# A change to a kernel

A Trainium2 kernel in Tile. Each change is traced through the code before it is run; then its result is given, and at the end why.

## The inputs

From the reference program:

~~~python
D_MODEL = 1024
BATCH = 1
SEQ = 512
DEPTH = 2
GRID_W = 64
CTX_LEN = 256
HEAD_DIM = 64
ATTN_W = D_MODEL // 2
N_Q_HEADS = ATTN_W // HEAD_DIM
N_KV_HEADS = max(1, N_Q_HEADS // 4)
GQA_GROUP = N_Q_HEADS // N_KV_HEADS
KV_W = N_KV_HEADS * HEAD_DIM
ROPE_AXIS_DIM = HEAD_DIM // 2
ROPE_THETA = 10000.0
Q_BLOCK = 128
FOURIER_W = D_MODEL // 4
FOURIER_GROUPS = 4
FOURIER_GROUP_DIM = FOURIER_W // FOURIER_GROUPS
HYENA_W = D_MODEL - ATTN_W - FOURIER_W
HYENA_BANDS = 16
HYENA_EMB = 1 + 2 * HYENA_BANDS
HYENA_FILTER_W = 64
HYENA_FAST_DECAY = 0.3
HYENA_SLOW_DECAY = 1.5
HYENA_TARGET = 1e-2
MIX_W = ATTN_W + FOURIER_W + HYENA_W
Q0 = 0
K0 = ATTN_W
V0 = K0 + KV_W
F0 = V0 + KV_W
H0 = F0 + FOURIER_W
IN_W = H0 + 3 * HYENA_W
D_FF = int(math.ceil(8 * D_MODEL / 3 / 128)) * 128
NORM_EPS = 1e-6
DEPTH_2 = 1
N_HEADS_DIL = D_MODEL // (2 * HEAD_DIM)
N_HEADS_NA = D_MODEL // (2 * HEAD_DIM)
WIDTH_DIL = N_HEADS_DIL * HEAD_DIM
WIDTH_NA = N_HEADS_NA * HEAD_DIM
NA_Q_ROWS = 4
def setup_inputs(seed=0):
    out = dict(first_inputs(seed))
    for name, value in second_inputs(seed + 1).items():
        if name != "x":
            out[name + "_2"] = value
    return out
def setup_inputs(seed=0):
    import zlib
    import numpy as np
    out = dict(_drawn_inputs(seed))
    spreads = {}
    factors = {'g_q': 8.0,
     'g_k': 8.0,
     'b_hy_conv': 7.871,
     'hy_b1': 2.955,
     'hy_fr1': 8.0,
     'hy_b2': 3.051,
     'hy_fr2': 8.0,
     'b_ffn_conv': 2.693,
     'g_out_dil_2': 3.976,
     'g_out_na_2': 4.962,
     'norm_ffn_g_2': 3.495,
     'b_group_2': 8.0,
     'b_router_2': 8.0,
     'norm_final_g_2': 2.915}
    for name, (base, spread) in spreads.items():
        noise = np.random.default_rng([zlib.crc32(name.encode()), seed]).standard_normal(out[name].shape)
        drawn = base * np.exp(spread * noise) if base else spread * noise
        out[name] = jnp.asarray(drawn.astype(out[name].dtype))
    for name, factor in factors.items():
        out[name] = (out[name] * factor).astype(out[name].dtype)
    return out
~~~

## The kernel

This version passes the check below. Parts that the changes do not touch are left out, as marked.

~~~python
import math
from collections import deque
from contextlib import contextmanager
import numpy as np
import concourse.bass as bass
import concourse.tile as tile
from concourse import mybir
F32 = mybir.dt.float32
F32R = mybir.dt.float32r
I32 = mybir.dt.int32
BF16 = mybir.dt.bfloat16
AF = mybir.ActivationFunctionType
# ... lines 13 to 33 left out
def consts():
# ... lines 35 to 44 left out
    for r in range(4):
        c_, s_ = trig(np.outer(4 * n128 + r, n128), 1024)
        hf.append(np.stack([c_, s_], 1))
        hi.append(np.stack([c_.T, s_.T], 1))
        c_, s_ = trig(np.outer(4 * n128 + r, n128), 512)
        tf.append(np.stack([s_, c_, -s_], 1))
# ... lines 51 to 68 left out
    for n in (512, 256):
# ... lines 70 to 77 left out
        zs.append(z[p])
        ds.append(dec[p].reshape(n // 128, 128, 256))
# ... lines 80 to 111 left out
class Vecs:
    def __init__(s):
        s.parts, s.off, s.n = [], {}, 0
    def add(s, name, a):
        a = np.asarray(a)
        if a.shape[0] < 128:
            a = np.concatenate([a, np.zeros((128 - a.shape[0],) + a.shape[1:], a.dtype)], 0)
        s.off[name] = (s.n, a.shape[1])
        s.parts.append(a)
        s.n += a.shape[1]
# ... lines 122 to 125 left out
def pack(I):
    I = {k: np.asarray(v) for k, v in I.items()}
# ... lines 128 to 158 left out
    for i in range(2):
        w = I["w_in"][i]
        win.append(np.concatenate([kchunk(w[:, 0:512], 512), kchunk(w[:, 512:768], 256), kchunk(w[:, 768:], 128)], 0))
# ... lines 162 to 201 left out
class FM:
    def __init__(s, K, nb, c=True, name="f"):
# ... lines 204 to 217 left out
    def part(s, p, kb, g):
        return s.xb(p, kb) if g == "x" else s.cb(p, kb)
    def mv(s, kb, g):
        return s.part(0, kb, g), s.part(1, kb, g)
# ... lines 222 to 225 left out
class Kern:
    def __init__(K, tc, A, off, out, dbg=None):
        K.tc, K.nc, K.A, K.off, K.out = tc, tc.nc, A, off, out
        K.dbg = dbg or {}
        K.n = 0
        K.bal = 0.0
        K.gate = None
        K.marks = []
    def pg(K, shape, dt, name):
        return K.pp.tile(shape, dt, tag="pg", name=name)
    def bank(K, shape, dt=F32, name="ps", tag="b"):
        return K.ps.tile(shape, dt, tag=tag, name=name, bufs=K.PS[tag])
    @contextmanager
    def psum(K, **tags):
        with K.tc.tile_pool(name="ps", bufs=1, space=PSUM, reuse_waits="tile") as K.ps:
            K.PS = tags
            yield
    def sm(K, shape, name, dt=F32, bufs=4):
        return K.sp.tile(shape, dt, tag=name, name=name, bufs=bufs)
    def t2(K, shape, name, dt=F32):
        return K.sq.tile(shape, dt, tag="t2", name=name, bufs=K.B_t2)
    def te(K, shape, name, dt=F32):
        return K.sq.tile(shape, dt, tag="te", name=name, bufs=K.B_te)
    def v(K, name, a=0, b=None):
        o, n = K.off[name]
        return K.cv[:, o + a:o + (n if b is None else b)]
    def phase(K, name):
        K.marks.append((name, K.nc.cur_bb.bb.instructions[-1].name))
# ... lines 254 to 260 left out
        K.lastmm = mm(out, st[1], mv[0], start=False, stop=stop)
    def wload(K, src, pg=None, off=None, pool=False):
        nc = K.nc
        raw = K.wp.tile([128, 1024], F32, tag="raw", name="raw", bufs=K.NRAW)
        if off is None:
            nc.sync.dma_start(raw, src)
        else:
            nc.gpsimd.indirect_dma_start(out=raw, out_offset=None, in_=src, in_offset=bass.IndirectOffsetOnAxis(ap=off, axis=0))
        if pg:
            hi, lo = pg([128, 1024], F32R, "whx"), pg([128, 1024], F32R, "wlx")
        else:
            hi = K.wp.tile([128, 1024], F32R, tag="whi", name="whi", bufs=K.NW)
            lo = K.wp.tile([128, 1024], F32R, tag="wlo", name="wlo", bufs=K.NW)
        nc.scalar.activation(hi, raw, AF.Copy)
        (nc.gpsimd if pool else nc.vector).tensor_tensor(lo, raw, hi.bitcast(F32), op=ALU.subtract)
# ... lines 276 to 279 left out
    def split(K, hi, lo, src, eng=None):
# ... lines 281 to 283 left out
    def rsqrt(K, v, n, mul, add, name="rs", bufs=4):
        nc = K.nc
        s = K.sm([128, n], name + "s", bufs=bufs)
        nc.vector.tensor_scalar(s, v, mul, add, op0=ALU.mult, op1=ALU.add)
# ... lines 288 to 293 left out
        K.cv = K.cp.tile([128, nv], F32, name="cv")
        nc.sync.dma_start(K.cv, A["cv"])
        K.ident = K.cp.tile([128, 128], F32, name="ident")
        nc.sync.dma_start(K.ident, A["ident"])
        K.identr = K.cp.tile([128, 128], F32R, name="identr")
        nc.vector.tensor_copy(K.identr, K.ident)
        K.nf = 0
        K.sgn = K.cp.tile([128, 19], F32, name="sgn")
        nc.sync.dma_start(K.sgn, A["sgn"])
        K.alt = K.cp.tile([128, 4, 4], F32R, name="alt")
        nc.vector.tensor_copy(K.alt.rearrange("p a b -> p (a b)"), K.sgn[:, 0:16])
        K.hyrn = [[None, None], [None, None]]
        K.hyk = [[None, None], [None, None]]
        K.hyq = [[None, None], [None, None]]
        K.cs = K.cp.tile([128, 8, 32], F32, name="cs")
# ... lines 309 to 311 left out
        K.mhalf = K.cp.tile([128, 16], F32, name="mhalf")
        nc.vector.memset(K.mhalf, -0.5)
        K.md = [[K.dp.tile([2, 1024], F32, name=f"md{i}{g}") if g in (2, 5) else None for g in range(6)] for i in range(2)]
        K.mc = [[None if g in (2, 5) else K.cp.tile([128, 8, 2], F32, name=f"mc{i}{g}") for g in range(6)] for i in range(2)]
        K.xd = K.dp.tile([768, 1024], F32, name="xd")
    def setup3(K):
        K.rope = K.cp.tile([128, 2, 4, 64], F32, name="rope")
# ... lines 319 to 323 left out
    def mod(K, i, groups, ahead=False, tag="m"):
        nc, A = K.nc, K.A
        for g in groups:
            ps = K.bank([128, 256], name="mps", tag=tag)
            for k in range(8):
                w = K.rm.tile([128, 1024], F32, tag="rawm", name="wm", bufs=K.NRM) if ahead else K.pg([128, 1024], F32, "wm")
                d = nc.sync.dma_start(w, A["wmod"][i, k * 128:k * 128 + 128, g * 1024:g * 1024 + 1024])
                if ahead:
# ... lines 332 to 362 left out
        K.nc.scalar.activation(junk, src, AF.Square, accum_out=ss)
    def to_h(K, xs, tb0, h, cols, dst=None):
# ... lines 365 to 370 left out
        for j, x in enumerate(xs):
            t = dst[j] if dst else K.pg([128, 1024], F32, "xn")
            nc.vector.tensor_scalar(t, x, r[:, j:j + 1], None, op0=ALU.mult)
            xn.append(t)
# ... lines 375 to 377 left out
        for kp in range(4):
            ps = K.bank([128, 2, 256], name="tps", tag="T")
            for q in range(2):
# ... lines 381 to 388 left out
                if B is None:
# ... lines 390 to 400 left out
    def gated(K, ins, gate=None):
        gate = gate or K.gate
        if gate is not None:
# ... lines 404 to 406 left out
    def ldr(K, shape, name, src, pg=None):
# ... lines 408 to 419 left out
    def butterfly(K, X, sg, names, pg=None):
        A, B = X
        pg = pg or K.pg
        Va = pg([128, 2, 2, 256], F32, names + "a")
        Vb = pg([128, 2, 2, 256], F32, names + "b")
        add, sub = ALU.add, ALU.subtract
# ... lines 426 to 433 left out
    def sums(K, P, names, pg=None):
        out = []
        for j in range(2):
# ... lines 437 to 439 left out
            out.append(t)
# ... lines 441 to 446 left out
        nc.vector.tensor_scalar(a, ps, b, fr, op0=ALU.add, op1=ALU.mult)
# ... lines 448 to 457 left out
    def whi(K, shape, dt, name):
        return K.wp.tile(shape, dt, tag="whi", name=name, bufs=K.NW)
    def wlo(K, shape, dt, name):
        return K.wp.tile(shape, dt, tag="wlo", name=name, bufs=K.NW)
    def filters(K):
# ... lines 463 to 472 left out
        for g in range(2):
            dec.append(K.pg([128, 1024], F32, f"dec{g}").rearrange("p (a b) -> p a b", a=4))
# ... lines 475 to 477 left out
        for p in range(2):
            nc.scalar.activation(hn[:, p, :, 0], hf[p][:, :, 1].bitcast(F32), AF.Copy, scale=-1.0)
            hf.append(hn[:, p])
        yield
        h2 = []
        for g in range(2):
# ... lines 484 to 489 left out
            h1 = K.t2([128, 512], "hh1")
            K.sin(h1[:m, :n], p1[:m, :n], K.v("hy_b1")[:m], K.v("hy_fr1")[:m])
            yield
# ... lines 493 to 496 left out
            h2.append(K.t2([128, 512], "hh2"))
            K.sin(h2[g][:m, :n], p2[:m, :n], K.v("hy_b2")[:m], K.v("hy_fr2")[:m])
            yield
        for i, g in ((0, 0), (0, 1), (1, 0)):
            r = slice(64 * i, 64 * i + 64)
            yield from K.filter(i, g, h2[g][r], w3[r], dec[g], hf)
    def filter(K, i, g, h2, w3, dec, hf):
# ... lines 504 to 508 left out
        for b in range(nb):
# ... lines 510 to 516 left out
            ab = K.t2([128, 2, 256], "hab")
# ... lines 518 to 526 left out
            kts.append(kt)
            yield
        for b in range(nb):
# ... lines 530 to 539 left out
            Fs.append(f)
            yield
        ae = K.te([128, 512], "altr")[:nb]
        nc.scalar.activation(ae, alt, AF.Copy)
        fin = K.bank([128, 24], name="fin")
        al, asum = fin[:, 0:16].rearrange("p (q c b) -> p c q b", q=2, c=2), fin[:, 16:18]
# ... lines 546 to 554 left out
        K.hyrn[i][g] = rn
# ... lines 556 to 559 left out
        K.hyq[i][g] = e
# ... lines 561 to 575 left out
        K.hyk[i][g] = kd
        for j, t in enumerate(V):
            nc.sync.dma_start(kd[j], t.rearrange("p a b c -> p (a b c)"))
        yield
    def dwconv(K, dst, ps, w, n):
        nc = K.nc
        nc.scalar.activation(dst, ps, AF.Identity, scale=w[1], bias=w[3])
        nc.vector.scalar_tensor_tensor(dst[:, 1:n], ps[:, 0:n - 1], w[0], dst[:, 1:n], op0=ALU.mult, op1=ALU.add)
        nc.vector.scalar_tensor_tensor(dst[:, 0:n - 1], ps[:, 1:n], w[2], dst[:, 0:n - 1], op0=ALU.mult, op1=ALU.add)
    def fm_prod(K, h, w, g, tag="b"):
        n = 512 if g == "x" else 256
        ps = K.bank([128, n], name="fps", tag=tag)
# ... lines 588 to 590 left out
    def mixer_in(K, i, pair, h, last):
# ... lines 592 to 595 left out
        T1 = K.t2([128, 2, 4, 64], "rt1")
        T2 = K.t2([128, 2, 4, 64], "rt2")
# ... lines 598 to 612 left out
        for p in range(3):
            pair(p)
            run(4)
            for tb in (2 * p, 2 * p + 1):
                if tb in tbs:
# ... lines 618 to 623 left out
                    side.extend(st[1:])
        wkv = [K.wk(K.wload(A["win"][i, 4 + j]), 256) for j in range(2)]
        kr = [K.te([128, 4, 2, 64], "krx"), K.te([128, 4, 2, 64], "krc")]
        for tb in range(6):
# ... lines 628 to 640 left out
            if tb == 3:
                side.extend(K.k_steps(i, q, kr[0], 0, T1, T2))
            if tb == 5:
                side.extend(K.k_steps(i, q, kr[1], 1, T1, T2))
        K.fd = K.dp.tile([6, 128, 1024], F32, name=f"fd{i}")
# ... lines 646 to 676 left out
        K.gate = K.lastmm
# ... lines 678 to 682 left out
        T, H = shape
# ... lines 684 to 691 left out
    def q_steps(K, i, q, ps, tb, T1, T2):
# ... lines 693 to 703 left out
        def s2():
            if tb < 4:
                z = K.t2([128, 1, 8, 64], "qz")
# ... lines 707 to 712 left out
        def s3():
            c0 = (tb % 4) * 128
            for hq in range(2):
                t = K.t2([128, 4, 2, 64], "qt", F32R)
# ... lines 717 to 728 left out
    def k_steps(K, i, q, x, c, T1, T2):
        nc = K.nc
        T = 2 if c else 4
# ... lines 732 to 739 left out
        def s2():
            if not c:
                z = K.t2([128, 4, 2, 64], "kz")
# ... lines 743 to 750 left out
        def s3(tb):
            t = K.t2([128, 2, 2, 2, 64], "kt", F32R)
# ... lines 753 to 788 left out
    def attn_unit(K, q, main, extra, vmain, vextra, dst, f32=False):
# ... lines 790 to 793 left out
        for j in range(2):
# ... lines 795 to 799 left out
            if bias is None:
# ... lines 801 to 805 left out
            E.append(e)
            sp.append(s)
# ... lines 808 to 818 left out
        for j in range(2):
            nc.scalar.activation(E[j], sp[j], AF.Exp, bias=nm[:, j:j + 1], scale=1.0 if main[j][3] is None else -1.0,
# ... lines 821 to 868 left out
        for b in range(nb):
            js = [j for j in range(2) if main[j][4] <= b < main[j][4] + main[j][0] // 128]
            c = slice(js[0] * 128, js[-1] * 128 + 128)
            for t in (hi, lo):
                mm.append((po[:, c], vmain[b], t[:, b, c], len(js)))
        if extra:
            for b in range(2):
                for p in range(2):
                    mm.append((po, vextra[b], xl[:, p, b], 2))
# ... lines 878 to 880 left out
        t = K.t2([64, 256], "pvl")
# ... lines 882 to 890 left out
    def attention(K, i, q, mixA, last):
# ... lines 892 to 894 left out
        def out(hi, lo):
            def dst(a, b):
                if b is None:
                    K.split(hi, lo, a)
                    return
                f = K.t2([128, 128], "pvf")
# ... lines 901 to 905 left out
        for qb in range(4 if last else 6):
            for hp in range(4):
# ... lines 908 to 917 left out
                yield
    def fourier(K, i, out, last, pg, t2):
# ... lines 920 to 923 left out
        wf = t2([128, 2, 256], "wf")
# ... lines 925 to 935 left out
        yield
        for g in (["x"] if last else ["x", "c"]):
            nb = 4 if g == "x" else 2
            ab = []
            for r in range(nb):
# ... lines 941 to 947 left out
                ab.append((tl[0][:, r % 2], tl[1][:, r % 2]))
                if r % 2:
                    yield
            for ob in range(2):
                P = {}
                for r0 in range(0, nb, 2):
# ... lines 954 to 963 left out
                    yield
                y = t2([128, 512], "foy")
                if g == "x":
                    e = t2([128, 2, 256], "foe")
                    nc.scalar.activation(e[:, 0, 0:128], P[2][:, 0:128], AF.Copy)
                    nc.scalar.activation(e[:, 1], P[3], AF.Copy)
                    ac = t2([128, 2, 256], "foac")
# ... lines 971 to 976 left out
                else:
                    m = 2.0 ** 0.5
                    y = y[:, 0:256]
                    e = t2([128, 128], "foe")
# ... lines 981 to 983 left out
                K.split(out.part(0, ob, g), out.part(1, ob, g), y)
                yield
    def hyena(K, i, out, last, pg, t2):
# ... lines 987 to 989 left out
        for gi, g in enumerate(["x"] if last else ["x", "c"]):
# ... lines 991 to 1002 left out
            for j in range(nb // 2):
                t = pg([128, 2, 2, 256], F32, f"kt{j}")
                K.gated(nc.sync.dma_start(t.rearrange("p a b c -> p (a b c)"), K.hyk[i][gi][j]))
                kt.append(t)
            ut = [pg([128, 4, 256], F32R, f"ut{z}") for z in range(2)]
            for r in range(nb):
# ... lines 1009 to 1012 left out
                if r % 2:
                    yield
            Sm = []
            for j in range(nb // 2):
                t = pg([128, 2, 2, 256], F32, f"us{j}")
                e = t2([128, 2, 256], "hue")
# ... lines 1019 to 1027 left out
                Sm.append(t)
                yield
            V = K.butterfly(Sm, 1, "uv", pg) if nb == 4 else Sm
            yield
            for v, k in zip(V, kt):
                m = pg([128, 2, 2, 256], F32, "um")
                for j in range(2):
# ... lines 1035 to 1038 left out
                    yield
# ... lines 1040 to 1051 left out
            yield
            for cb in range(2):
# ... lines 1054 to 1066 left out
                t = t2([128, 512], "hyt")[:, :n]
# ... lines 1068 to 1073 left out
                for r in range(nb):
# ... lines 1075 to 1085 left out
                    if r % 2:
                        yield
                nc.vector.tensor_tensor(t, t, x0[:, cb, 0:n], op=ALU.mult)
                K.split(out.part(0, cb, g), out.part(1, cb, g), t)
                yield
# ... lines 1091 to 1094 left out
    def down(K, y, tbs, items, first, tag="b"):
        nc = K.nc
        n = len(items)
        for tb in tbs:
# ... lines 1099 to 1113 left out
        xs = {}
        for tb in tbs:
# ... lines 1116 to 1118 left out
    def pair(K, i, w, p, y, xs, h, G, cols, last=False):
        nc = K.nc
        tb = (2 * p, 2 * p + 1)
# ... lines 1122 to 1135 left out
        K.to_h([xs[t] for t in tb], tb[0], h, cols, ys)
    def grows(K, i, w, last):
        return [K.mrow(i, 5 if w else 2, tb) for tb in ((0,) if last else (0, 4))]
    def ffn(K, i, pair, h, y, last, tail, filler):
# ... lines 1140 to 1144 left out
        def flush(pend):
            items = []
            for act, j0 in pend:
                for b in range(2):
                    w = K.wload(A["wdown"][i, j0 + b])
                    items.append(((lambda tb, act=act, b=b: act.st(b, tb)), w))
# ... lines 1151 to 1153 left out
        for j in range(NFF):
# ... lines 1155 to 1170 left out
            for g in gs:
                n = 512 if g == "x" else 256
                t = []
                for s in range(2):
# ... lines 1175 to 1177 left out
                    t.append(c)
                nc.scalar.activation(t[0], t[0], AF.Silu)
                nc.gpsimd.tensor_tensor(t[1], t[0], t[1], op=ALU.mult)
                K.split(act.part(0, j % 2, g), act.part(1, j % 2, g), t[1])
            if j % 2 == 1:
# ... lines 1183 to 1185 left out
                pend.append((act, j - 1))
        K.gate = K.lastmm
# ... lines 1188 to 1192 left out
    def layer(K, i):
        nc, A = K.nc, K.A
        last = i == 1
        K.share = 0.5 if last else 0.3
# ... lines 1197 to 1200 left out
        def wpool():
            return tc.tile_pool(name="wp", bufs=1)
        with wpool() as K.wp:
# ... lines 1204 to 1231 left out
            if i == 0:
                yd = K.dp.tile([6, 128, 1024], F32, name="yd")
                with K.psum(S=3, T=2, o=1, m=1, b=1):
# ... lines 1235 to 1237 left out
                    def outA(tb, hf):
                        def f():
                            if hf == 0:
                                K.ya = K.wp.tile([128, 1024], F32, tag="raw", name="ya", bufs=K.NRAW)
# ... lines 1242 to 1249 left out
                    for n, _ in enumerate(K.attention(i, q, mixA, last)):
                        if n % 4 < 2 and side:
                            side.popleft()()
                        if n % 4 == 3:
                            side.extend([outA(n // 4, hf) for hf in range(2)])
# ... lines 1255 to 1262 left out
        if i == 1:
            with tc.tile_pool(name="fx", bufs=1) as fx:
# ... lines 1265 to 1268 left out
                def side():
                    yield from K.fourier(i, mixF, last, fpg, ft2)
                    K.phase(f"hy{i}")
                    yield from K.hyena(i, mixH, last, fpg, ft2)
# ... lines 1273 to 1276 left out
        with wpool() as K.wp:
            if i == 0:
                with K.psum(b=7, m=1):
                    K.phase(f"hy{i}")
                    K.drive(K.fourier(i, mixF, last, K.pg, K.t2), K.hyena(i, mixH, last, K.pg, K.t2), 1)
# ... lines 1282 to 1306 left out
        K.xs = K.xload(tbs, i == 0)
        K.G = K.grows(i, 0, i == 1)
        K.down(y, tbs, [((lambda tb, b=b: (mixF if b < 2 else mixH).st(b % 2, tb)), ws[b]) for b in range(4)], False)
    def second(K, h):
        nc, A = K.nc, K.A
        y, xs, G = K.y, K.xs, K.G
        K.mf = [K.pg([128, 2, 512], F32, f"mf{b}") for b in range(4)]
        K.acc = [K.t2([128, 512], f"acc{b}") for b in range(2)]
        mix = FM(K, 8, False, "mix2")
        with K.psum(S=3, T=2, o=1, b=2):
# ... lines 1317 to 1319 left out
            for p in range(2):
                K.pair(1, 1, p, y, xs, h, G, (K.v("gm2"), None), True)
                for kb in (2 * p, 2 * p + 1):
# ... lines 1323 to 1325 left out
                    V.append(K.vsplit(ps))
# ... lines 1327 to 1332 left out
            for n in range(8):
                K.phase(f"head{n}")
                side = deque(K.head_steps(n + 1, h, T)) if n < 7 else deque()
                if n == 3:
                    vf = []
                    side.extend([(lambda j=j: K.vna(j, h, vf)) for j in range(4)])
                if n == 6:
                    side.extend([(lambda b=b: K.mix_split(mix, b)) for b in range(4)])
                if n == 7:
                    K.w2raw = []
                    for k in range(4):
                        t = K.pg([128, 1024], F32, "w2raw")
                        nc.sync.dma_start(t, A["wout2"][4 + k])
                        K.w2raw.append(t)
                    ro = K.branch_norm(0)
                    xs = {}
                    for half in range(2):
# ... lines 1350 to 1355 left out
                        side.extend([(lambda tb=tb, out=out: out(tb)) for tb in range(4)])
                        if half == 0:
                            side.extend([(lambda b=b: K.mix_split(mix, b)) for b in range(4, 7)])
# ... lines 1359 to 1361 left out
                if n == 3:
                    V = []
                    for kb in range(4):
# ... lines 1365 to 1367 left out
                        V.append(K.vsplit(ps))
# ... lines 1369 to 1371 left out
        ps = K.bank([128, 4], name="oss")
        for tb in range(4):
# ... lines 1374 to 1394 left out
    def vna(K, j, h, vf):
        w = K.wk(K.wload(K.A["win2"][20 + j]), 128)
        ps = K.fm_prod(h, w, "x")
# ... lines 1398 to 1401 left out
        vf.append(t)
# ... lines 1403 to 1406 left out
        K.nc.scalar.activation(hi, f, AF.Copy, scale=gain)
        K.nc.vector.scalar_tensor_tensor(lo, f, gain, hi.bitcast(F32), op0=ALU.mult, op1=ALU.subtract)
    def head_steps(K, n, h, T):
        nc, A = K.nc, K.A
        br, hp = divmod(n, 4)
        T[n] = [None] * 4
        def qk(s):
# ... lines 1414 to 1416 left out
            lo = K.px([128, 2, 512], F32R, "s2l") if s else K.t2([128, 512], "qlo", F32R)
# ... lines 1418 to 1433 left out
        def bias():
            bt = []
            for hh in range(2):
# ... lines 1437 to 1442 left out
                bt.append(b)
            T[n][3] = bt
        return [lambda: qk(0), lambda: qk(1), bias]
    def heads(K, n, T, V, side):
# ... lines 1447 to 1449 left out
        fb = K.mf[n // 2][:, n % 2]
        acc = K.acc[br]
        for qp in range(2):
            def tokv(ap):
                return K.perm(ap)[:, 32 * qp:32 * qp + 32, :] if br else ap[:, qp * 256:qp * 256 + 256]
            def locv(ap):
                return K.loc(ap) if br else ap
            for hh in range(2):
                main = []
                k0 = 0
                for j in range(2):
                    qb = 2 * qp + j
                    if br == 0:
                        m, kb, o = 512, 0, 384 - qb * 128
                    else:
                        m, kb, o = ((256, 0, 384), (384, 0, 0), (384, 1, 0), (256, 2, 640))[qb]
                        k0 = qp
                    main.append((m, KH[:, hh, kb * 128:kb * 128 + m], KL[:, hh, kb * 128:kb * 128 + m], bt[hh][:, o:o + m], kb - k0))
                nb = 4 if br == 0 else 3
                vst = [V[k0 + b][:, 2 * hp + hh].rearrange("p a b -> p (a b)") for b in range(nb)]
                def dst(a, b, hh=hh):
                    r = slice(64 * hh, 64 * hh + 64)
                    nc.vector.tensor_tensor(tokv(fb[r]), locv(a), locv(b), op=ALU.add)
                K.attn_unit([Q[:, hh, (2 * qp + j) * 128:(2 * qp + j) * 128 + 128] for j in range(2)], main, None, vst, None, dst)
                if side:
                    side.popleft()()
            f = tokv(fb)
            if hp == 0:
                nc.gpsimd.tensor_tensor(tokv(acc), f, f, op=ALU.mult)
            else:
                sq = K.t2([128, 256], "pvs")
                nc.gpsimd.tensor_tensor(locv(sq), f, f, op=ALU.mult)
                nc.gpsimd.tensor_tensor(tokv(acc), tokv(acc), locv(sq), op=ALU.add)
    def second_tail(K, mix, xs):
        nc, A = K.nc, K.A
        mo = K.pg([128, 512], F32, "moec")
        nc.sync.dma_start(mo, A["moec"])
        wr = K.pg([128, 8, 20], F32, "wrt")
        nc.sync.dma_start(wr.rearrange("p k n -> p (k n)"), A["wrt"])
        nc.gpsimd.tensor_tensor(wr, wr, K.v("gf2").unsqueeze(2).to_broadcast([128, 8, 20]), op=ALU.mult)
        K.eqm = K.rp.tile([128, 256], BF16, name="eqm")
        nc.scalar.activation(K.eqm, mo[:, 128:384], AF.Copy)
        lg = K.rp.tile([128, 4, 20], F32, name="rlg")
        G = K.row(A["grow"][1:2], "gfin")
        gf = K.row(A["grow"][0:1], "gf2")
        xnd = K.dp.tile([512, 1024], F32, name="xnd")
        K.yb = [K.dp.tile([n * 128 + 1, 1024], F32, name=f"yb{n}") for n in (17, 4)]
        z = K.pg([1, 1024], F32, "zrow")
        nc.gpsimd.memset(z, 0.0)
        for n, y in zip((17, 4), K.yb):
            nc.scalar.dma_start(y[n * 128:n * 128 + 1, :], z)
        lt = K.bank([128, 4, 20], name="rtp", tag="r")
        K.phase("wout2")
        ws = [K.wconv(t, False) for t in K.w2raw]
        ro = K.branch_norm(1)
        K.wstream(5)
        for tb in range(4):
            K.out2(xs[tb], mix, 4, tb, ws, ro[:, tb:tb + 1])
            K.route_in(xs[tb], tb, gf, xnd, wr, lt, lg)
        K.phase('route')
        K.wstream(K.WDEPTH)
        idx, wrow, pos, tl, sl, wsl, nov = K.route(lg, mo)
        K.phase('moe')
        K.wrow = wrow
        fin = K.order[-2:]
        S = K.pg([128, 2, 4, 128], F32R, "fS")
        T = {}
        def scatter_from():
            io = mo[:, 0:128]
            for z, j in enumerate(fin):
                m, u = K.rp.tile([128, 2, 4], F32, name=f"fm{z}"), K.rp.tile([128, 4], F32, name=f"fu{z}")
                nc.vector.tensor_scalar(m, tl, float(j), None, op0=ALU.is_equal)
                t = K.rp.tile([128, 2, 4], F32, name=f"ft{z}")
                nc.vector.scalar_tensor_tensor(t, sl, 1.0, m, op0=ALU.add, op1=ALU.mult)
                nc.vector.tensor_tensor(u, t[:, 0], t[:, 1], op=ALU.add)
                nc.vector.tensor_scalar(u, u, 1.0, None, op0=ALU.subtract)
                o = K.pg([128, 4, 128], F32, "fo")
                nc.vector.tensor_tensor(o, io.unsqueeze(1).to_broadcast([128, 4, 128]), u.unsqueeze(2).to_broadcast([128, 4, 128]),
                                        op=ALU.is_equal)
                ps = K.bank([128, 4, 128], name="fsp", tag="T")
                for b in range(4):
# ... lines 1531 to 1538 stand in the diff
                    if ahead:
                        t = K.pg([128, 1024], F32, "yg")
                    else:
                        t = K.wp.tile([128, 1024], F32, tag="raw", name="raw", bufs=K.NRAW)
# ... lines 1543 to 1557 stand in the diff
                    K.early[tb, h] = K.bank([128, 512], name="fsc", tag="Tg"[h])
                    part(K.early[tb, h], tb, h, 0)
        K.early = {}
        K.moe(K.order, xnd, idx, wsl, K.wnext, fin, T, scatter_from, rest)
        for tb in range(4):
# ... lines 1563 to 1583 stand in the diff
                nc.vector.scalar_tensor_tensor(xs[tb], xs[tb], r, G, op0=ALU.mult, op1=ALU.mult)
            nc.sync.dma_start(K.out[tb * 128:tb * 128 + 128, :], xs[tb])
    def route_in(K, x, tb, gf, xnd, wr, lt, lg):
        nc = K.nc
        xt = K.pg([128, 8, 128], F32, "xt")
        for h in range(2):
            ps = K.bank([128, 4, 128], name="rxt", tag="T")
            for k in range(4):
                nc.tensor.transpose(ps[:, k], x[:, (4 * h + k) * 128:(4 * h + k) * 128 + 128], K.ident)
            K.ev(xt[:, 4 * h:4 * h + 4], ps)
        for k in range(8):
            nc.tensor.matmul(lt[:, tb], xt[:, k], wr[:, k], start=(k == 0), stop=(k == 7))
        ss = K.sm([128, 1], "mss")
        K.sumsq(x, ss)
        r = K.rsqrt(ss, 1, 1.0 / D, EPS, "mr")
        nc.vector.scalar_tensor_tensor(lg[:, tb], lt[:, tb], r, K.v("bgr"), op0=ALU.mult, op1=ALU.add)
        xn = K.pg([128, 1024], F32, "xn")
        nc.vector.scalar_tensor_tensor(xn, x, r, gf, op0=ALU.mult, op1=ALU.mult)
        nc.sync.dma_start(xnd[tb * 128:tb * 128 + 128, :], xn)
    def route(K, lg, mo):
        nc = K.nc
        tt, ts, stt = nc.vector.tensor_tensor, nc.vector.tensor_scalar, nc.vector.scalar_tensor_tensor
        red = nc.vector.tensor_reduce
        def sm(shape, name, dt=F32):
            return K.rp.tile([128] + shape, dt, name=name)
        io, e16, r15, tok, dsc, wc = mo[:, 0:128], mo[:, 384:400], mo[:, 400:416], mo[:, 416:420], mo[:, 420:424], mo[:, 424:466]
        dv = dsc.unsqueeze(1).to_broadcast([128, 4, 4])
        def first_max(v, name):
            m, o, t = sm([4], name + "m"), sm([4, 4], name + "o"), sm([4], name + "t")
            red(m, v, axis=AX.X, op=ALU.max)
            tt(o, v, m.unsqueeze(2).to_broadcast([128, 4, 4]), op=ALU.is_equal)
            tt(o, o, dv, op=ALU.mult)
            red(t, o, axis=AX.X, op=ALU.max)
            tt(o, o, t.unsqueeze(2).to_broadcast([128, 4, 4]), op=ALU.is_equal)
            return m, o
        gm, go = first_max(lg[:, :, 0:4], "rg")
        ge, gw = sm([4, 4], "rge"), sm([4], "rgw")
        tt(ge, lg[:, :, 0:4], gm.unsqueeze(2).to_broadcast([128, 4, 4]), op=ALU.subtract)
        nc.scalar.activation(ge, ge, AF.Exp)
        tmp = sm([4, 4, 4], "rtmp")
        tt(tmp, lg[:, :, 4:20].rearrange("p t (g e) -> p t e g", g=4), go.unsqueeze(2).to_broadcast([128, 4, 4, 4]), op=ALU.mult)
        el = sm([4, 4], "rel")
        red(el, tmp, axis=AX.X, op=ALU.add)
        m1, o1 = first_max(el, "ra")
        e2 = sm([4, 4], "re2")
        stt(e2, o1, -1e30, el, op0=ALU.mult, op1=ALU.add)
        m2, o2 = first_max(e2, "rb")
        OH = sm([2, 4, 4, 4], "roh")
        for c, o in enumerate((o1, o2)):
            tt(OH[:, c], o.unsqueeze(2).to_broadcast([128, 4, 4, 4]), go.unsqueeze(3).to_broadcast([128, 4, 4, 4]), op=ALU.mult)
        OH = OH.rearrange("p c t g e -> p c (t g e)")
        M = sm([64], "rM", BF16)
        tt(M, OH[:, 0], OH[:, 1], op=ALU.add)
        R = K.bank([128, 96], name="rank", tag="r2")
        tri, one = K.eqm[:, 0:128], K.eqm[:, 128:256]
        nc.tensor.matmul(R[:, 0:64], tri, M, start=True, stop=False)
        for b in (1, 2, 3):
            nc.tensor.matmul(R[:, 16 * b:64], one, M[:, 0:64 - 16 * b], start=False, stop=b == 3)
        for b in range(4):
            nc.tensor.matmul(R[:, 64:80], one, M[:, 16 * b:16 * b + 16], start=b == 0, stop=b == 3)
        rk, n = R[:, 0:64], R[:, 64:80]
        o = sm([32], "ro")
        nc.vector.memset(o[:, 0:16], 0.0)
        ov = o[:, 16:32]
        ts(ov, n, 128.0, None, op0=ALU.is_gt)
        stt(ov, n, 256.0, ov, op0=ALU.is_gt, op1=ALU.add)
        stt(ov, n, 384.0, ov, op0=ALU.is_gt, op1=ALU.add)
        a = o
        for j, d in enumerate((1, 2, 4, 8)):
            b = sm([32], f"rp{j}")
            nc.vector.memset(b[:, 0:16], 0.0)
            tt(b[:, 16:32], a[:, 16:32], a[:, 16 - d:32 - d], op=ALU.add)
            a = b
        inc = a[:, 16:32]
        pre = a[:, 15:31]
        nov = sm([1], "rnov", I32)
        nc.vector.tensor_copy(nov, inc[:, 15:16])
        g, hi = sm([64], "rg1"), sm([64], "rhi")
        ts(g, rk, 128.0, None, op0=ALU.is_ge)
        stt(hi, rk, 256.0, g, op0=ALU.is_ge, op1=ALU.add)
# ... lines 1664 to 1685 left out
        pi = K.bank([128, 24], name="ridx", tag="r2")
        for j in range(8):
            nc.tensor.matmul(pi, B[:, j], At[:, j // 4, j % 4], start=(j == 0), stop=(j == 7))
        idx = sm([24], "ridx", I32)
        nc.vector.tensor_copy(idx, pi)
        j7 = io[:, 0:7].unsqueeze(2).to_broadcast([128, 7, 16])
        u, w = sm([7, 16], "ru"), sm([7, 16], "rw7")
        tt(u, j7, pre.unsqueeze(1).to_broadcast([128, 7, 16]), op=ALU.is_ge)
        tt(w, j7, inc.unsqueeze(1).to_broadcast([128, 7, 16]), op=ALU.is_lt)
        tt(u, u, w, op=ALU.mult)
        tt(u, u, e16.unsqueeze(1).to_broadcast([128, 7, 16]), op=ALU.mult)
        ex = sm([7], "rex")
        red(ex, u, axis=AX.X, op=ALU.add)
        wrow = sm([7, 6], "rwr", I32)
        stt(wrow, ex.unsqueeze(2).to_broadcast([128, 7, 6]), 768.0, wc.rearrange("p (j c) -> p j c", c=6), op0=ALU.mult, op1=ALU.add)
        red(gw, ge, axis=AX.X, op=ALU.add)
        nc.vector.reciprocal(gw, gw)
        W = sm([2, 4], "rw")
        dd, s = sm([4], "rdd"), sm([4], "rs1")
        tt(dd, m2, m1, op=ALU.subtract)
        nc.scalar.activation(dd, dd, AF.Exp)
        ts(s, dd, 1.0, None, op0=ALU.add)
        nc.vector.reciprocal(s, s)
        tt(W[:, 0], s, gw, op=ALU.mult)
        tt(W[:, 1], W[:, 0], dd, op=ALU.mult)
        aw = K.t2([128, 2, 4, 24], "raw_")
        for c in range(2):
            tt(aw[:, c], ae[c], W[:, c].unsqueeze(2).to_broadcast([128, 4, 24]), op=ALU.mult)
        ap = K.t2([128, 2, 2, 4, 24], "rap", F32R)
        K.split(ap[:, 0], ap[:, 1], aw)
        pw = K.bank([128, 24], name="rwsl", tag="r")
        for j in range(16):
            nc.tensor.matmul(pw, B[:, j % 8], ap[:, j // 8, j % 8 // 4, j % 4], start=(j == 0), stop=(j == 15))
        wsl = sm([24], "rwsl")
        nc.vector.tensor_copy(wsl, pw)
        p, u, m = sm([2, 4], "rpp"), sm([2, 4], "rpu"), sm([2, 2, 4], "rpm")
        Z = (17 * 128.0, 4 * 128.0)
        stt(p, tl, 128.0, sl, op0=ALU.mult, op1=ALU.add)
        ts(u, tl, 15.5, None, op0=ALU.is_gt)
        stt(u, tl, 18.5, u, op0=ALU.is_lt, op1=ALU.mult)
        stt(m[:, 0], tl, 13.5, u, op0=ALU.is_lt, op1=ALU.add)
        ts(m[:, 1], tl, 18.5, None, op0=ALU.is_gt)
        pi2 = sm([2, 2, 4], "rpos", I32)
        stt(u, u, -256.0, p, op0=ALU.mult, op1=ALU.add)
        for z, (q, d) in enumerate(((u, 0.0), (p, 19 * 128.0))):
            stt(m[:, z], q, Z[z] + d, m[:, z], op0=ALU.subtract, op1=ALU.mult)
            ts(pi2[:, z], m[:, z], Z[z], None, op0=ALU.add)
        return idx, wrow, (pi2[:, 0], pi2[:, 1]), tl, sl, wsl, nov
    def wraw(K, j, c):
        nc, A = K.nc, K.A
        K.nraw += 1
        if K.nraw % 2 == 0 or j >= 19:
            raw = K.wp.tile([128, 1024], F32, tag="raw", name="raw", bufs=K.NRAW)
        else:
            raw = K.pg([128, 1024], F32, "rawp")
        if j < 16:
            nc.sync.dma_start(raw, A["wexp"][(6 * j + c) * 128:(6 * j + c + 1) * 128, :])
        else:
            nc.gpsimd.indirect_dma_start(out=raw, out_offset=None, in_=A["wexp"],
                                         in_offset=bass.IndirectOffsetOnAxis(ap=K.wrow[:, j - 16, c:c + 1], axis=0))
        return raw
    def wstream(K, depth):
        while len(K.wq) < depth and K.wn < 19 * 6:
            j, c = K.order[K.wn // 6], K.wn % 6
            K.wq.append((c, j, K.wraw(j, c)))
            K.wn += 1
    def wconv(K, raw, pool, pg=False):
        nc = K.nc
        if pg:
            hi, lo = K.pg([128, 1024], F32R, "whx"), K.pg([128, 1024], F32R, "wlx")
        else:
            hi = K.wp.tile([128, 1024], F32R, tag="whi", name="whi", bufs=K.NW)
            lo = K.wp.tile([128, 1024], F32R, tag="wlo", name="wlo", bufs=K.NW)
        nc.scalar.activation(hi, raw, AF.Copy)
        (nc.gpsimd if pool else nc.vector).tensor_tensor(lo, raw, hi.bitcast(F32), op=ALU.subtract)
        return hi, lo
    def wnext(K, j, cs):
        out = []
        for c in cs:
            c_, j_, raw = K.wq.popleft()
            assert (c_, j_) == (c, j)
# ... lines 1767 to 1779 stand in the diff
        def rows(x):
            t = [K.pg([128, 8, 128], F32R, f"xgt{p}") for p in range(2)]
            for h in range(2):
                ps = K.bank([128, 4, 128], name="xgp", tag="T")
                for k in range(4):
                    nc.tensor.transpose(ps[:, k], x[:, (4 * h + k) * 128:(4 * h + k) * 128 + 128], K.ident)
                K.split(t[0][:, 4 * h:4 * h + 4], t[1][:, 4 * h:4 * h + 4], ps)
            return t
        def up(j, t, w):
            ps = K.bank([128, 512], name="gups", tag="g")
            for k in range(8):
                K.mm3(ps, (t[0][:, k], t[1][:, k]), (w[k // 2][0][:, k % 2], w[k // 2][1][:, k % 2]), k == 0, k == 7)
            a = K.t2([128, 256], "ma")
            nc.scalar.activation(a, ps[:, 0:256], AF.Silu)
            nc.vector.scalar_tensor_tensor(a, a, wsl[:, j:j + 1], ps[:, 256:512], op0=ALU.mult, op1=ALU.mult)
            return a
        def act(a):
            pt = K.bank([128, 2, 128], name="mat", tag="T")
            for k in range(2):
                nc.tensor.transpose(pt[:, k], a[:, k * 128:k * 128 + 128], K.ident)
            s = K.t2([128, 2, 2, 128], "mas", F32R)
            K.split(s[:, 0], s[:, 1], pt)
            return s
        def down(j, s, w):
# ... lines 1804 to 1810 stand in the diff
                for k in range(2):
                    K.mm3(ps, (s[:, 0, k], s[:, 1, k]), (w[k][0][:, c], w[k][1][:, c]), k == 0, k == 1)
                if j in fin:
                    K.split(y[0][:, c], y[1][:, c], ps)
                else:
                    K.ev(y[:, c], ps)
            if j not in fin:
                z, r = (0, j - 2 * (j > 15)) if j < 19 else (1, j - 19)
                nc.scalar.dma_start(K.yb[z][r * 128:r * 128 + 128, :], y)
        tiles = list(tiles)
        xs = deque(load(j) for j in tiles[:2])
        t = rows(xs.popleft())
        prev = None
        for i, j in enumerate(tiles):
            if i + 2 < len(tiles):
                xs.append(load(tiles[i + 2]))
            w = [K.wk(v, 512) for v in weights(j, range(4))]
            a = up(j, t, w)
            if xs:
                t = rows(xs.popleft())
            if prev:
                down(*prev)
            prev = (j, act(a), weights(j, (4, 5)))
            if mid and i == 4:
                mid()
        if rest:
            rest()
        down(*prev)
    def px(K, shape, dt, name):
        return K.wp.tile(shape, dt, tag="px", name=name, bufs=K.NPX)
    def build(K):
        tc = K.tc
        K.NRAW, K.NW, K.NRM, K.B_t2, K.B_te = 4, 4, 2, 8, 6
        NP = 26
        with tc.tile_pool(name="cp", bufs=1) as K.cp, tc.tile_pool(name="sp", bufs=1) as K.sp, \
             tc.tile_pool(name="pp", bufs=NP) as K.pp, tc.tile_pool(name="dp", bufs=1, space=DRAM) as K.dp:
            K.setup()
            with tc.tile_pool(name="sq", bufs=1) as K.sq:
                with tc.tile_pool(name="rm", bufs=1) as K.rm:
                    K.layer(0)
                K.layer(1)
                with tc.tile_pool(name="wp2", bufs=1) as K.wp:
                    K.NRAW, K.NW, K.NPX = 2, 2, 8
                    mix, xs = K.second(FM(K, 8, False, "h"))
            with tc.tile_pool(name="wp3", bufs=1) as K.wp, tc.tile_pool(name="sq2", bufs=1) as K.sq, tc.tile_pool(name="rp", bufs=1) as K.rp, K.psum(b=2, T=2, g=2, r=1, r2=1):
                K.NRAW, K.NW, K.B_t2 = 9, 4, 4
                K.nraw, K.wn, K.wq, K.wrow, K.WDEPTH = 0, 0, deque(), None, 18
                K.order = list(range(10)) + [16, 17, 18] + list(range(10, 16))
                K.second_tail(mix, xs)
def kernel(**inputs):
    import concourse.bacc as bacc
    from concourse.bass_utils import run_bass_kernel_spmd
    A, off = pack(inputs)
    nc = bacc.Bacc("TRN2", target_bir_lowering=False, num_devices=1)
    arrays, aps = {}, {}
    for k, a in A.items():
        arrays["in_" + k] = a
        aps[k] = nc.dram_tensor("in_" + k, a.shape, mybir.dt.from_np(a.dtype), kind="ExternalInput").ap()
    out = nc.dram_tensor("out", (L, D), F32, kind="ExternalOutput").ap()
    with tile.TileContext(nc, schedule_with_timeline_sim=True) as tc:
        Kern(tc, aps, off, out).build()
    r = run_bass_kernel_spmd(nc, [arrays], core_ids=[0])
    return r.results[0]["out"].reshape(1, L, D)
~~~

## The check

Each version is built for the chip and then run in the instruction-level simulator with its race detector on. The run must end, and the outputs must be finite and agree with the reference within bounds. A version can fail by a data race, a semaphore race, a deadlock, NaN or inf, wrong values, a read of memory that it has not written, or a refusal by the build. The simulator fills memory that was never written with NaN and refuses most reads of bytes that still belong to an earlier tile. Tile gives a tile its slot at its first write; tiles of one tag take their slots in the order in which the code first writes them, while other ready work may be reordered; a deadlock over slots is found when the kernel is built.

## Change 1, to the kernel above

~~~diff
--- before.py
+++ after.py
@@ -1531,8 +1531,8 @@
                     nc.tensor.transpose(ps[:, b], o[:, b], K.ident)
                 K.ev(S[:, z], ps)
         def gather(z, ahead):
-            def add(t, tb):
-                (nc.gpsimd if ahead and tb == 3 else nc.vector).tensor_tensor(xs[tb], xs[tb], t, op=ALU.add)
+            def add(t, tb, c):
+                (nc.gpsimd if ahead and c == 1 else nc.vector).tensor_tensor(xs[tb], xs[tb], t, op=ALU.add)
             ts = []
             for tb in range(4):
                 for c in range(2):
@@ -1543,15 +1543,19 @@
                     nc.gpsimd.indirect_dma_start(out=t, out_offset=None, in_=K.yb[z],
                                                  in_offset=bass.IndirectOffsetOnAxis(ap=pos[z][:, c, tb:tb + 1], axis=0))
                     if ahead:
-                        ts.append((t, tb))
+                        ts.append((t, tb, c))
                     else:
-                        add(t, tb)
+                        add(t, tb, c)
             for t in ts:
                 add(*t)
         def part(ps, tb, h, z):
             for p in range(2):
                 nc.tensor.matmul(ps, S[:, z, tb], T[z][p][:, h * 512:h * 512 + 512], start=(z == 0 and p == 0), stop=(z == 1 and p == 1))
         def rest():
+            rv = nc.values_load(nov[0:1, 0:1], min_val=0, max_val=7)
+            with K.tc.If(rv > 3):
+                K.moe(range(19, 23), xnd, idx, wsl)
+                gather(1, False)
             gather(0, True)
             for tb in range(2):
                 for h in range(2):
@@ -1563,21 +1567,17 @@
             for h in range(2):
                 ps = K.early.get((tb, h))
                 if ps is None:
-                    ps = K.bank([128, 512], name="fsc")
+                    ps = K.bank([128, 512], name="fsc", tag="b" if tb == 2 else ("r", "r2")[h])
                     part(ps, tb, h, 0)
                 part(ps, tb, h, 1)
                 c = slice(h * 512, h * 512 + 512)
                 nc.vector.tensor_tensor(xs[tb][:, c], xs[tb][:, c], ps, op=ALU.add)
-        rv = nc.values_load(nov[0:1, 0:1], min_val=0, max_val=7)
-        with K.tc.If(rv > 3):
-            K.moe(range(19, 23), xnd, idx, wsl)
-            gather(1, False)
         K.phase('final')
         for tb in range(4):
             ss = K.sm([128, 1], "fss")
             K.sumsq(xs[tb], ss)
             r = K.rsqrt(ss, 1, 1.0 / D, EPS, "fr")
-            if tb < 3:
+            if tb < 0:
                 nc.gpsimd.tensor_tensor(xs[tb], xs[tb], G, op=ALU.mult)
                 nc.scalar.activation(xs[tb], xs[tb], AF.Copy, scale=r)
             else:
@@ -1767,13 +1767,17 @@
             out.append(K.wconv(raw, j < 16 and c == (2 if j == K.order[-1] else 2 + 3 * (c > 3)), c > 3))
             K.wstream(K.WDEPTH)
         return out
+    def page(K, j, name):
+        if j < 19:
+            return K.pg([128, 1024], F32, name)
+        return K.wp.tile([128, 1024], F32, tag="raw", name=name, bufs=K.NRAW)
     def moe(K, tiles, xnd, idx, wsl, weights=None, fin=(), T=None, mid=None, rest=None):
         nc, A = K.nc, K.A
         if not weights:
             def weights(j, cs):
                 return [K.wconv(K.wraw(j, c), False) for c in cs]
         def load(j):
-            x = K.pg([128, 1024], F32, "xg")
+            x = K.page(j, "xg")
             nc.gpsimd.indirect_dma_start(out=x, out_offset=None, in_=xnd,
                                          in_offset=bass.IndirectOffsetOnAxis(ap=idx[:, j:j + 1], axis=0))
             return x
@@ -1804,7 +1808,7 @@
             if j in fin:
                 T[fin.index(j)] = y = [K.pg([128, 1024], F32R, f"yf{p}") for p in range(2)]
             else:
-                y = K.pg([128, 1024], F32, "yt")
+                y = K.page(j, "yt")
             for h in range(2):
                 c = slice(h * 512, h * 512 + 512)
                 ps = K.bank([128, 512], name="mdps", tag="b")
~~~

### Trace

1. The hunks, in order.
(a) `add` takes `c`; in the ahead gather the c==1 adds go to gpsimd instead of the tb==3 adds.
(b) `ts` carries a triple, and `rest()` now opens with `values_load` and the `If` holding `K.moe(range(19, 23), ...)` and `gather(1, False)`.
(c) Late `fsc` banks move from default tag "b" to "b" for tb 2 and "r"/"r2" for tb 3. The old `If` at the end is gone.
(d) `if tb < 0` sends all four final rows down the vector branch.
(e) New `page`: tag "pg" for j<19, tag "raw" in `K.wp` otherwise.
(f) `load` and `down` take x and y from `page`.

2. Hunk a operands. `ts.append((t, tb, c))` followed by `add(*t)` gives three arguments, and the direct call is `add(t, tb, c)`, so arity agrees. For tb 0, c=0 is a vector add into xs[0] and c=1 a gpsimd add into the same xs[0]. Both operands are SBUF F32 tiles, since t is a "pg" page filled by DMA, so no PSUM operand reaches gpsimd. The two adds are a read-modify-write chain across engines on one tile. Tile tracks that dependence and emits the semaphore. Sums keep the same order up to rounding.

3. What is live when `rest()` starts? The order is 0..9, 16, 17, 18, 10..15, so `fin` is [14, 15]. In the last trip (j=15, i=18) `down(*prev)` runs for 14, then `prev = (15, act(a), weights(15,(4,5)))`. `K.wconv(..., c > 3)` puts the four converted tiles of c 4,5 in "pg" as whx/wlx. `act` leaves one "mas" in t2. All 114 raws have been popped from `K.wq`, so no raw of the main stream remains unread. Tiles written before the `If` and held over it are therefore four pages, one t2 slot, T[0] (two pages), S, the xs tiles and long-lived rows. The y of tile 15 is not yet written.

4. Does t2 (B_t2=4) starve inside the `If` with s15 held? Three slots remain. Inner first-write order is a19, s19, a20, s20, a21, s21, a22, s22. a19 dies at its transposes and s19 dies at down(19), which stands before act(20). With s19 and a20 live, s20 takes the slot a19 left. The middle trip has s20, a21, then s21 after down(20). The last has s21, a22, s22. Never more than three are needed, so the count suffices.

5. Do the weights cycle? For j>=19 `weights` is the local function with `wconv(..., False)`, using whi/wlo with NW=4. Tile 19 takes 0..3, c4,c5 reuse two after up(19). Tile 20's c0,c1 take the other two; c2,c3 can take slots freed by up(20)'s own first matmuls or by down(19), which is written after up(20). down(19) does not depend on up(20): it needs s19, the c4,c5 weights, a "b" bank and its y. It may therefore be issued first as ready work, unless y's slot stops it. Previously y sat in "pg"; now it sits in "raw", so that must be counted.

6. The raw order is x19, x20, x21, 19:c0..c3, 19:c4,c5, x22, 20:c0..c3, y19, 20:c4,c5, 21:c0..c3, y20, and so on, with nine slots. At y19's turn the live tiles are x21, x22 and at worst 20:c0..c3. x19 died in the first `rows`, x20 in the second, and the last of 19's raws, c4,c5, are converted after up(19). That is six, and y19 makes seven. y19 gets a slot even if 20:c2,c3 still wait for whi; down(19) completes, freeing two whi/wlo slots. Earlier, up to 19:c5, nine are live in the strictest count: x19, x20, x21 and six raws, exactly nine, and x22 waits only for rows(x19). Later trips have fewer x tiles: tile 22 has its raws plus y21. The last down(22) has only y. The circle is cut by `K.NRAW = 9`.

7. Do T banks or pages block that early down? T order is rows19 (2), rows20 (2), mat19, rows21 (2), mat20; rows20 precedes mat19 in code and depends only on x20. mat19 needs a19 only. down uses only tag "b", whose earlier users (down 14) end before. Inner "pg" use shrinks to the `xgt` pairs, four pages for two tiles at a time. Known holdings outside are about eleven to fourteen of 26: xs (their pool is in left-out lines), S, T[0], four weights, rows. Room remains.

8. Does the `If` wait for anything after it? `nov`, `idx`, `wsl` and `K.wrow` come from `route`, before the main moe. yb[1] has its zero row from `nc.scalar.dma_start(y[n * 128:n * 128 + 1, :], z)`, and tiles 19..22 write all 512 other rows before `gather(1, False)` reads it. yb[1] is read nowhere else, so skipping the branch reads nothing unwritten. `pos[1]` and xs are ready. Nothing from tile 15's down is used.

9. Inner recursion: `fin=()`, `mid=None`, `rest=None`, so `down` takes the `not in fin` path, T is untouched and `rest` does not re-enter. z,r = (1, j-19) gives rows 0..3. wrow column j-16 runs 3..6 of seven, and idx column 19..22 of 24. All are in bounds.

10. Does moving the `If` alter values? It adds the overflow rows to xs before instead of after the other additions. Addition commutes up to rounding; normalisation comes after all. gather(0) reads yb[0], whose rows 0..16 come from tiles 0..13 and 16..18, all downed before `rest`. Tile 15's rows come through S and T.

11. PSUM. The early banks take T, g, T, g after the `If`, so inner T and g users come before in both code and tag order. After them only down(15), on "b", is left. Late: tb 2 takes both "b" slots after mdps; tb 3 takes "r" and "r2". Previous holders there are lt/pw and rank/ridx, read out in `route_in` and `route` (`nc.vector.tensor_copy(wsl, pw)`, `nc.vector.tensor_copy(idx, pi)`). [128,512] F32 is 2 KiB, one bank, and the pool has 2+2+2+1+1 = 8. Each bank carries one group, started by `z == 0 and p == 0`. By the Trainium skill's PSUM page, a start clears the written bits of the whole bank; with one group per bank no other sum is harmed.

12. Final branch: `if tb < 0` is never true, so `scalar_tensor_tensor(xs, xs, r, G, mult, mult)` runs on vector for every tb. Same product; r is [128,1] and G is a row tile. Legal.

13. Weighing. The riskiest new access is y19 drawn from "raw" behind tile 20's four weights while down(19) is to free whi/wlo; step 6 closes it with seven of nine slots. Second is the t2 slot held over the `If`, closed by step 4. What remains is how the builder treats tiles held over an `If`, but these are plain tracked tiles. No fault was found, so a pass is forecast.

Verdict before the run: it passes the check (chance of passing: 81 in 100).

### Result

The version deadlocked.

~~~text
DeadlockException: Deadlock detected!
Tile ma_20754 (needed by I-20668, BassTileConditionalBlock from kernel.py::1556) is waiting for a slot of tag 't2' of pool 'sq2' (bufs=4); only 1 of that tag's slots is held (by mas_20643), but this control-flow block can't start until as many are free as its body uses.
If the tiles on a line above must be live at the same time, raise bufs= for their tag or give some of them another tag.
  line 1874, in kernel: with tile.TileContext(nc, schedule_with_timeline_sim=True) as tc:
~~~

## Trying a fix

The block at line 1556 is the moved `If`. Its body needs tag 't2' of pool 'sq2' (bufs=4), but one slot is held by mas_20643: tile 15's `s` from `act(a)`, last read by `down(*prev)` after `rest()`. The body writes eight t2 tiles, an `ma` and a `mas` for each of 19 to 22, and the block reserves slots before starting. Step 4 counted three live tiles; the refusal with three slots free implies that four are wanted. Moving the `If` into `rest()` set this off. That `down` cannot go first: its "b" banks follow the body's in tag order. The carried tile therefore needs a slot outside t2. Fewer inner `mas` tiles would still leave four `ma`, and a larger bufs might raise the reservation. "pg" has 26 slots.

~~~diff
--- before.py
+++ after.py
@@ -1798,9 +1798,12 @@
             nc.vector.scalar_tensor_tensor(a, a, wsl[:, j:j + 1], ps[:, 256:512], op0=ALU.mult, op1=ALU.mult)
             return a
-        def act(a):
+        def act(a, j):
             pt = K.bank([128, 2, 128], name="mat", tag="T")
             for k in range(2):
                 nc.tensor.transpose(pt[:, k], a[:, k * 128:k * 128 + 128], K.ident)
-            s = K.t2([128, 2, 2, 128], "mas", F32R)
+            if rest and j == tiles[-1]:
+                s = K.pg([128, 2, 2, 128], F32R, "mas")
+            else:
+                s = K.t2([128, 2, 2, 128], "mas", F32R)
             K.split(s[:, 0], s[:, 1], pt)
             return s
@@ -1835,5 +1838,5 @@
             if prev:
                 down(*prev)
-            prev = (j, act(a), weights(j, (4, 5)))
+            prev = (j, act(a, j), weights(j, (4, 5)))
             if mid and i == 4:
                 mid()
~~~

Only tile 15's `mas` moves to a page, so all four t2 slots can be free when the `If` starts. Raw, whi, wlo, T, g and b have no printed tile held across it. The body writes eight `xgt` pages; about thirteen of 26 are likely held outside, now including `mas`, so that reservation should fit. No SBUF is added. The risk is a page holder in left-out lines or another fault hidden behind this one. Chance of passing: 79 in 100.

The patched version passed the check.

The run confirms that the build's deadlock goes once tile 15's "mas" leaves t2; the patched version was not run on a chip. The patch cures the fault for the check and keeps the `If` in `rest()`. It gives up one of the 26 pages until the last `down`. The figure of about thirteen pages held guesses at left-out lines; the pass shows only that the pages sufficed. No other printed place needs the same mend.

## Why change 1 failed

The rule is that an `If` body is scheduled as one unit, and the block starts only when as many slots of each tag are free as its body uses for tiles first written in it. It comes from the message and from Tile's treatment of conditional blocks. Before the change the `If` stood after `K.moe` had returned, so every "mas" of the main stream had its reader in front of the block, and all of t2 could be free.

On a chip. The build stops while the instructions are being ordered, so no program exists and nothing reaches a chip.

The trace in hindsight. Step 4 went wrong: "Never more than three are needed, so the count suffices." It let slots be handed out one by one inside the block, as in straight code, and so took the peak of live tiles for what the block needs at its start.

Step 3 had listed the held slot correctly. Step 8 asked "Does the `If` wait for anything after it?" but tested only data, never a slot whose reader is printed after `rest()`.

Steps 6 and 7 use the same kind of count. Step 6's seven of nine is not the measure: the body writes more than nine raw tiles, so by the same rule all nine should be free at entry. Nor is step 7's "four pages for two tiles at a time", since the body writes eight `xgt` pages. Neither tag is named by the message, and the patched version passed with "raw" as it was and one more page held in "pg".

Step 13 calls the held t2 slot "closed by step 4", which it was not. It passes over the deciding question, how the builder treats tiles held over an `If`, with "these are plain tracked tiles".

To carry over. When a Tile `If` is moved, count for each tag the slots its body uses for tiles first written in it, up to `bufs`, and check that so many can be free before the block starts. A tile of that tag written before the block and read only after it can close a deadlock.
